# A change to a kernel

A Trainium2 kernel in raw Bass. Each change is traced through the code before it is run; then its result is given, and at the end why.

## The inputs

From the reference program:

~~~python
D_MODEL = 1024
BATCH = 1
SEQ = 256
DEPTH = 2
CHUNK = 64
Q_BLOCK = 128
N_A_LAYERS = DEPTH // 2
N_B_LAYERS = DEPTH - N_A_LAYERS
EPS = 1e-6
NEG = -1e30
A_HEADS = 16
A_HEAD_DIM = D_MODEL // A_HEADS
IDX_HEADS = 8
IDX_DIM = 64
TOPK_MAX = 256
A_IN_COLS = A_HEADS * A_HEAD_DIM + 2 * A_HEAD_DIM + IDX_HEADS * IDX_DIM + IDX_DIM + IDX_HEADS
N_BUCKETS = 32
MAX_DISTANCE = 128
B_HEADS = 16
QK_NOPE = 64
QK_ROPE = 32
QK_DIM = QK_NOPE + QK_ROPE
V_DIM = 64
KV_LORA = 256
Q_LORA = 384
ROPE_THETA = 10000.0
D_FF = 4 * D_MODEL
DEPTH_2 = 1
MLSTM_HEADS = 4
MLSTM_HEAD_DIM = D_MODEL // MLSTM_HEADS
MLSTM_WIDTH = MLSTM_HEADS * MLSTM_HEAD_DIM
MLSTM_CONV = 4
MLSTM_CHUNK = 128
ATTN_GROUPS = ((128, 1), (512, 4), (2048, 16))
ATTN_HEADS_PER_GROUP = 8
ATTN_HEAD_DIM = 64
ATTN_N_GROUPS = len(ATTN_GROUPS)
ATTN_HEADS = ATTN_N_GROUPS * ATTN_HEADS_PER_GROUP
ATTN_WIDTH = ATTN_HEADS * ATTN_HEAD_DIM
ATTN_OUT = ATTN_HEADS_PER_GROUP * ATTN_HEAD_DIM
ATTN_BLOCK = 128
def setup_inputs(seed=0):
    out = dict(first_inputs(seed))
    for name, value in second_inputs(seed + 1).items():
        if name != "x":
            out[name + "_2"] = value
    return out
def setup_inputs(seed=0):
    import zlib
    import numpy as np
    out = dict(_drawn_inputs(seed))
    spreads = {}
    factors = {'a_q_norm': 8.0,
     'a_k_norm': 8.0,
     'kv_norm': 8.0,
     'kv_lora_norm': 8.0,
     'k_norm': 8.0,
     'b_attn_norm': 8.0,
     'b_q_lora_norm': 8.0,
     'b_q_norm': 8.0,
     'norm_mix_g_2': 8.0,
     'conv_b_2': 200.0,
     'mlstm_norm_g_2': 47.006,
     'norm_ffn_g_2': 6.544,
     'rel_bias_2': 2.9,
     'norm_final_g_2': 20.171}
    for name, (base, spread) in spreads.items():
        noise = np.random.default_rng([zlib.crc32(name.encode()), seed]).standard_normal(out[name].shape)
        drawn = base * np.exp(spread * noise) if base else spread * noise
        out[name] = __import__('jax').numpy.asarray(drawn.astype(out[name].dtype))
    for name, factor in factors.items():
        out[name] = (out[name] * factor).astype(out[name].dtype)
    return out
~~~

## The kernel

This version passes the check below. Parts that the changes do not touch are left out, as marked.

~~~python
from contextlib import ExitStack
import math
import numpy as np
import concourse.bass as bass
from concourse import mybir
F32 = mybir.dt.float32
F32R = mybir.dt.float32r
BF16 = mybir.dt.bfloat16
ALU = mybir.AluOpType
ACT = mybir.ActivationFunctionType
AX = mybir.AxisListType.X
P = 128
SEQ = 256
NB = SEQ // P
D = 1024
KT = D // P
CHUNK = 64
EPS = 1e-6
# ... lines 19 to 24 left out
B_HEADS, NOPE, ROPE, V_DIM = 16, 64, 32, 64
QK_DIM = NOPE + ROPE
KV_LORA, Q_LORA = 256, 384
# ... lines 28 to 41 left out
N_RAW, N_SPLIT = 2, 3
SLOT = 2048
# ... lines 44 to 81 left out
def program(nc, t):
    ctx = ExitStack()
    def sb(name, shape, dt=F32):
        return ctx.enter_context(nc.sbuf_tensor(name, shape, dt))
    def sem(name):
        return ctx.enter_context(nc.semaphore(name))
    with ctx:
        sb("fill_front", [P, 96])
        raw = [sb(f"raw{i}", [P, SLOT]) for i in range(N_RAW)]
        whi = [sb(f"whi{i}", [P, SLOT], F32R) for i in range(N_SPLIT)]
        wlo = [sb(f"wlo{i}", [P, SLOT], F32R) for i in range(N_SPLIT)]
        hres = sb("hres", [P, NB, D])
# ... lines 94 to 96 left out
        landing = sb("landing", [P, 2 * SLOT])
# ... lines 98 to 114 left out
        down_raw = sb("down_raw", [P, 3072])
        with nc.sbuf_tensor("arena", [P, 20480], F32) as arena:
# ... lines 117 to 121 left out
        skew_a = nc.dram_tensor("skew_a", (16, P, SEQ), F32, kind="Internal")
        skew_c = nc.dram_tensor("skew_c", (24, P, SEQ), F32, kind="Internal")
        def area(at, *dims, rows=P):
            n = int(np.prod(dims))
            v = arena[0:rows, at:at + n]
            if len(dims) == 2:
                v = v.rearrange("p (a b) -> p a b", b=dims[1])
            if len(dims) == 3:
                v = v.rearrange("p (a b c) -> p a b c", b=dims[1], c=dims[2])
            return v
        junk = area(2048, NB, D)
        late_junk = area(18944, 512)
        b_junk = area(18432, 512)
        done = {}
        def plan(name, events):
            s = sem(name)
            for n, e in enumerate(events):
                assert e not in done, e
                done[e] = (s, n + 1)
            return s
        chunks = []
        def add(name, loads, n, lo="pool", down=None):
            chunks.append({"name": name, "loads": loads, "n": n, "lo": lo, "down": down})
            return len(chunks) - 1
        def kview(w):
# ... lines 147 to 158 left out
        for j in range(2):
            for half in range(2):
                add(f"q{j}{'ab'[half]}", [(0, 4, 512, 0, 512, w_in[:, 4 * half:4 * half + 4, A_Q + 512 * j:A_Q + 512 * j + 512])],
                    SLOT, "dve" if j == half == 0 else "pool")
        for j in range(4):
            rows(f"wo{j}", kview(t["a_w_o"][0]), 2 * j, 2, D, lo="dve" if j == 3 else "pool")
# ... lines 165 to 167 left out
        def mlp_chunks(i):
# ... lines 169 to 174 left out
            for x, (kind, j) in enumerate(seq):
# ... lines 176 to 178 left out
                else:
                    rows(f"mlp{i}.d{j}", down[i], 2 * j, 2, D, lo=lo)
# ... lines 181 to 189 left out
        cols("ukv0", wukv, 0, 1024, k=2, lo="dve")
        cols("ukv1", wukv, 1024, 1024, k=2)
        for j in range(1, 4):
            cols(f"uq{j}", wuq, 384 * j, 384, k=3)
        for j in range(4):
            rows(f"bo{j}", kview(t["b_w_o"][0]), 2 * j, 2, D)
        mlp_chunks(1)
        def halves_of(name, j, c0):
            for half in range(2):
                add(f"{name}{j}{'ab'[half]}", [(0, 4, 512, 0, 512, w_in2[:, 4 * half:4 * half + 4, c0 + 512 * j:c0 + 512 * j + 512])],
                    SLOT, "pool" if (name, j) == ("vm", 0) else "dve")
# ... lines 201 to 220 left out
        for j in range(4):
            rows(f"co{j}", kview(t["w_out_2"][0]), 2 * j, 2, D, lo="dve")
# ... lines 223 to 227 left out
            seq += [("g", p + 1), ("u", p + 1), ("d", p)]
        seq.append(("d", NF - 1))
        for x, (kind, j) in enumerate(seq):
            lo = "pool" if x < 2 else "dve"
            if kind == "d":
                rows(f"ffn.d{j}", wd, 2 * j, 2, D, down=(2, j))
            else:
                cols(f"ffn.{kind}{j}", wg if kind == "g" else wu, STEP * j, STEP, lo=lo)
        NC = len(chunks)
# ... lines 237 to 245 stand in the diff
        prev_raw, prev_split = [None] * NC, [None] * NC
        last_raw, last_split = {}, {}
        n_ring, at_split, turn_of = 0, N_SPLIT - 1, None
        for c in range(NC):
            chunk = chunks[c]
# ... lines 251 to 257 stand in the diff
                if name == "ffn.g0":
                    turn_of = at_split + 1
                if name.startswith("ffn."):
                    j = int(name[5:])
                    at_split = (turn_of + ((0 if j == 0 else 2) if name[4] == "g" else (j + 1) % 2)) % N_SPLIT
                else:
                    at_split = (at_split + 1) % N_SPLIT
                split_of[c] = at_split
                prev_split[c] = last_split.get(at_split)
                last_split[at_split] = c
                low_n[chunk["lo"]] += 1
                low[c] = low_n[chunk["lo"]]
            prev_raw[c] = last_raw.get(raw_of[c])
            last_raw[raw_of[c]] = c
            count[raw_of[c]] += 16 * len(chunk["loads"])
            landed[c] = count[raw_of[c]]
        chunk_done = {}
        step_sem = sem("chunk_read")
# ... lines 276 to 280 left out
        full_sem = [sem(f"bank{b}_full") for b in range(8)]
        read_sem = [sem(f"bank{b}_read") for b in range(8)]
# ... lines 283 to 288 left out
        plan("norm_mean_ready", [f"{n}.ms{b}" for n in norms for b in range(2) if n not in ("A", "M0", "B", "M1")])
# ... lines 290 to 293 left out
        HI = sem("activation_high_ready")
# ... lines 295 to 307 left out
        s_const = sem("constants_landed")
        s_ident = sem("identity_landed")
        s_first = sem("first_weights_landed")
        plan("first_weights_high_ready", ["A.first"])
        s_vrow_pool = sem("vectors_landed_by_gpsimd")
        s_ones = sem("vector_rows_cleared")
        s_gain = sem("first_gain_landed")
        s_tab_const = sem("table_constants_landed")
        s_x = [sem(f"x_landed{b}") for b in range(NB)]
        s_tab = sem("tables_stored")
        s_skew = sem("bias_rows_shifted")
        s_toep_a = sem("bias_landed_a")
        s_toep = [sem(f"bias_landed{i}") for i in range(2)]
        s_out = sem("output_stored")
        s_fing = sem("final_gain_landed")
        act_step = sem("act_step")
        dve_step = sem("dve_step")
        pool_step = sem("pool_step")
        plan("constants_cast", ["cast"])
        plan("ones_written", ["ones"])
        plan("a_input_mean_ready", ["A.ms"])
# ... lines 329 to 332 left out
        plan("a_mean_ready", ["A.k.ms", "A.q.ms0", "A.q.ms1"])
# ... lines 334 to 347 left out
        plan("key_latent_summed", ["B.ckd"])
# ... lines 349 to 353 left out
        plan("query_sums_ready", [f"B.q.ms{j}" for j in (0, 3)])
# ... lines 355 to 386 left out
        up_full, half_done = sem("mlp_up_full"), sem("mlp_half_copied")
        sum_done = sem("mlp_halves_summed")
        sq_done, hhi_done, hlo_done = sem("mlp_square_done"), sem("mlp_high_done"), sem("mlp_low_done")
        down_done = sem("mlp_down_done")
        gu_full, silu_done = sem("ffn_gate_up_full"), sem("ffn_silu_done")
        gate_scaled = sem("ffn_gate_scaled")
        down_steps = {2: NF}
        hidden_step = sem("hidden_sums_step")
        hidden_high, hidden_low = sem("hidden_high_ready"), sem("hidden_low_ready")
        down_sum = sem("down_weight_sums_step")
        down_high_raw, down_high_sum = sem("down_weight_high_ready"), sem("down_sum_high_ready")
        down_low_raw, down_low_sum = sem("down_weight_low_ready"), sem("down_sum_low_ready")
        seven_done = sem("down_seven_read")
# ... lines 400 to 408 left out
        A = {"q": area(0, NB, 1024), "sq": area(2048, NB, 1024), "qT": area(4096, KT, SEQ),
             "qiT": area(6144, 4, SEQ), "kiT": area(7168, SEQ), "kvw": area(7424, NB, 200),
             "kid": area(7824, NB, 128), "kdup": area(8080, NB, 128), "kT": area(8336, SEQ),
             "score": area(8592, NB, SEQ), "P": area(9104, 4, 384), "PT": area(10640, 2, 384),
             "o": area(12304, 4, 512), "toep": area(14352, 16, SEQ)}
        vrows = area(14352, 2, P)
        lrow_a, lrow_c = area(14608, 512, rows=16), area(19472, 512, rows=24)
        one_hot_a, one_hot_c = area(15632, 512, rows=32), area(18448, 512, rows=32)
        off_c = area(18960, 512, rows=24)
        casts = area(19984, 2, P)
        relb = area(20240, 64, rows=32)
        half_buf, sum_buf, sqr_buf = area(4096, 2, 512), area(5120, 512), area(5632, 512)
        B = {"k": area(0, NB, 2048), "q": area(4096, NB, 2048), "v": area(8192, NB, 1024),
             "kT": area(10240, 16, SEQ), "qT": area(14336, 16, SEQ), "ckv": area(18432, NB, 288),
             "R": area(19008, NB, 2 * ROPE), "Ra": area(19136, NB, 2 * ROPE), "Rb": area(19264, NB, 2 * ROPE),
             "lsq": area(19392, 288), "zsq": area(10240, 3, SEQ), "ksq": area(16384, 2 * NB, 512), "qsq": area(19680, NB, 384), "lastsq": area(17408, NB, 384),
             "P": area(4096, 4, 384), "PT": area(6144, 2, 384), "o": area(0, 4, 512)}
        C = {"qa": area(0, 12, SEQ), "ka": area(3072, 12, SEQ), "qk": area(6144, 16, SEQ),
             "vm": area(10240, NB * M_HEADS, 257), "so": area(12296, NB, 1024),
             "hm": area(14344, NB, 1024),
             "acc": area(14344, 2, SEQ), "toep": area(16392, 2, GROUPS * SEQ),
             "gT": area(16392, 2, SEQ, rows=M_HEADS), "g": area(16904, 4, SEQ, rows=M_HEADS),
             "E": area(17928, 2, 384), "ST": area(19080, 2, 384),
             "va": area(6144, NB, 1536), "gate": area(10240, 16, SEQ), "P": area(17928, 2, 1152),
             "PT0": area(14344, 2, 768), "PT1": area(9216, 2, 384), "rd": area(15880, SEQ), "y": area(16136, SEQ),
             "junk": area(19464, SEQ),
             "pa": area(0, KT, SEQ), "m": area(2048, 2, 2 * SEQ)}
        neg_row = area(16904 + 2 * SEQ, SEQ + P, rows=M_HEADS)
        ones4 = area(18184, SEQ, rows=M_HEADS)
        down_hi = [down_split[:, 7168 * j:7168 * j + 3584] for j in range(2)]
# ... lines 439 to 445 stand in the diff
        hidden_lo = [xB_flat[:, 2048 * j + 1024:2048 * j + 2048] for j in range(2)]
        gate_buf, rs_row = area(18432, 512), area(18944, SEQ)
        fin_g = area(19456, D)
        fin = area(10240, NB, D)
        seven = {"M1": (4, 1, 0), "M2": (3, 3, 2), "M3": (2, 7, 1), "M4": (1, 2, 6),
                 "M5": (5, 4, 3), "M6": (6, 5, 5), "M7": (7, 6, 4)}
        SEVEN = ("M1", "M6", "M7", "M5", "M2", "M3", "M4")
        ss4, sd, rs, ms = st[:, 314:318], st[:, 2:4], st[:, 4:6], st[:, 0:2]
        spare = st[:, 320:321]
# ... lines 455 to 465 left out
        ckd, ckroot, cks = st[:, 480:484], st[:, 484:488], st[:, 488:490]
        rmean, kbase, qbase, csum = st[:, 490:492], st[:, 492:494], st[:, 494:496], st[:, 310:312]
# ... lines 468 to 479 left out
        const_loads = [(relb[:, 16:40], t["rel_bias_2"]), (one_hot_c, t["c_one_c"]), (off_c, t["c_off_c"]),
                       (casts[:, 0, :], t["c_chunk_mask"]), (casts[:, 1, :], t["c_later"]),
                       (pick_row[:, :], t["c_pick"]), (rope[:, :, :], t["c_rope"]),
                       (ropeg[:, :], t["k_norm"][NOPE:QK_DIM].partition_broadcast(P)), (turn_tab[:, :], t["c_turn"]),
# ... lines 484 to 494 left out
        vrow_loads += [(vrows[V_BK:V_BK + 1, 0, 0:NOPE], t["k_norm"][0:NOPE].unsqueeze(0)),
                       (vrows[V_BQ:V_BQ + 1, 0, 0:QK_DIM], t["b_q_norm"]),
                       (vrows[V_BQ:V_BQ + 1, 0, QK_DIM:P], t["b_q_norm"][:, NOPE:QK_DIM]),
# ... lines 498 to 504 left out
        def _(pe):
# ... lines 506 to 555 left out
            def down_products(c, xh, xl, start, stop, closing, skip=False, banks=(0, 1, 2, 3), quarters=(0, 1, 2, 3)):
                hi, lo = slot(c, 2, D)
# ... lines 558 to 566 left out
            def open_residual(tag):
                for b in range(4):
                    open_bank(f"{tag}.res{b}", res_banks.get(tag, (0, 1, 2, 3))[b])
            def residual_step(tag, j, x, ready, quarters=(0, 1, 2, 3)):
# ... lines 571 to 574 left out
                ins = down_products(c, lambda k, blk: x[:, 0, 2 * j + k, blk * P:blk * P + P],
                                    lambda k, blk: x[:, 1, 2 * j + k, blk * P:blk * P + P],
                                    j == 0, j == 3, names if j == 3 else None,
                                    banks=res_banks.get(tag, (0, 1, 2, 3)), quarters=quarters)
# ... lines 579 to 651 left out
            def seven_products(s, p, order, loop=None, start=False, closing=None, part=None):
                def count(at):
                    return along([at(x) for x in loop[0]], loop[1]) if loop else at(p)
                if part in (None, 0):
                    pe.wait_ge(down_low_raw, count(lambda x: whole_count(s, x)))
                    pe.wait_ge(down_low_sum, count(lambda x: sums_count(s, x)))
                    pe.wait_ge(hidden_low, count(lambda x: whole_count(s, x)))
# ... lines 659 to 667 left out
            def four_products(s, n):
# ... lines 669 to 671 left out
                wh, wl = [w[p % 2][:, 0:2 * D].rearrange("p (k n) -> p k n", n=D) for w in (down_hi, down_lo)]
# ... lines 673 to 972 left out
            def queries_b(j, banks, between=None):
                c = index[f"uq{j}"]
                hi, lo = slot(c, 3, 384)
                weights(c)
                for blk, b in enumerate(banks):
                    out = open_bank(f"uq{j}.{blk}", b)
                    for k in range(3):
                        ins = three(out[:, 0:384], cqT[:, 0, k, blk * P:blk * P + P], cqT[:, 1, k, blk * P:blk * P + P],
                                    hi[:, k, :], lo[:, k, :], k == 0, k == 2)
                    close_bank(ins, f"uq{j}.{blk}")
                    if between and blk == 0:
                        between()
                chunk_done[c] = full[f"uq{j}.1"]
# ... lines 986 to 1006 left out
            def keys_turned(us, banks):
                pe.wait_ge(*read[f"ukv{us[0] // 4}.3"])
                pe.wait_ge(*done[f"B.kr{us[0] // 4}"])
                for u, b in zip(us, banks):
                    heads_turned("k", u, b)
            def queries_turned(us, banks):
                for u, b in zip(us, banks):
                    wait_read(f"uq{u // 2}.1")
                    heads_turned("q", u, b)
            for nt in range(3):
                pe.wait_ge(*done[f"B.z{nt}.lo"])
            queries_b(0, (4, 5), latent_turned)
            for nt in range(3):
                wait_read(f"B.z{nt}")
            out = open_bank("B.zz", 2)
            for blk in range(NB):
                for nt in range(3):
                    ins = nc.tensor.matmul(out[:, blk:blk + 1], B["zsq"][:, nt, blk * P:blk * P + P], ones_sq[:, 0:1],
                                           start=nt == 0, stop=nt == 2)
            close_bank(ins, "B.zz")
            for k in range(2):
                wait_read(f"B.cT{k}")
            keys_values(0, (3, 6, 7, 2))
# ... lines 1030 to 1038 stand in the diff
            queries_turned((2, 3), (3, 6))
            queries_turned((4, 5), (0, 1))
            def logits_b(h):
                if h % 2 == 0:
                    wait_read(f"B.qT{h // 2}")
                    wait_read(f"B.kT{h // 2}")
                out = open_bank(f"B.h{h}.S", logit_bank[h % 4])
                for blk, c0, w in ((0, 0, 128), (1, 128, 256)):
                    nc.tensor.matmul(out[:, c0:c0 + w], B["qT"][:, h, blk * P:blk * P + P],
                                     B["kT"][:, h, 0:w], start=True, stop=False, skip_group_check=True)
# ... lines 1049 to 1051 left out
            def between_b(i):
                if i == 1:
                    queries_turned((6, 7), (6, 7))
# ... lines 1055 to 1272 left out
            def ffn_turn(p, loop=None, closing=None, cut_at=3):
                def count(at):
                    return along([at(x) for x in loop[0]], loop[1]) if loop else at(p)
                wide_step(f"g{p + 1}", 0, count(lambda x: low[index[f"ffn.g{x + 1}"]]), (hidden_step, count(free_up)))
                seven_products(2, p, SEVEN[:cut_at], loop, False, closing, 0)
                wide_step(f"u{p + 1}", 0, count(lambda x: low[index[f"ffn.u{x + 1}"]]),
                          (gate_scaled, count(lambda x: x + 2)))
# ... lines 1280 to 1289 left out
        def _(sp):
            for b in range(NB):
                sp.dma_start(hres[:, b, :], t["x"][0, b * P:b * P + P, :]).then_inc(s_x[b], 16)
            def load(c):
                for off, k, n, col, w, src in chunks[c]["loads"]:
                    dst = raw_bufs[raw_of[c]][:, off:off + k * n].rearrange("p (k n) -> p k n", n=n)
                    sp.dma_start(dst[:, :, col:col + w], src).then_inc(raw_sem[raw_of[c]], 16)
# ... lines 1297 to 1304 left out
            def static(c):
                if c in started:
                    return
                started.add(c)
                if chunks[c]["down"] == (2, 0):
                    sp.wait_ge(*full["pb1.1"])
                if chunks[c]["down"] == (2, 1):
                    sp.wait_ge(*done["C.m3.lo"])
                if prev_raw[c] is not None:
                    freed([c])
                load(c)
            def ring(cs, view, row0, is_down, r):
# ... lines 1317 to 1320 left out
                dst = raw_bufs[raw_of[c]]
                if is_down:
                    src = view[:, bass.ds(r * (2 * dj) + 2 * j0, 2), :]
                    dst = dst.rearrange("p (k n) -> p k n", n=D)
# ... lines 1325 to 1327 left out
                sp.dma_start(dst, src).then_inc(raw_sem[raw_of[c]], 16)
# ... lines 1329 to 1331 left out
            static(0)
            for dst, src in tab_loads:
                sp.dma_start(dst, src).then_inc(s_tab_const, 16)
            static(1)
            c = 2
            while c < NC:
                name = chunks[c]["name"]
                if name in ("mlp0.u0", "mlp1.u0"):
                    i = int(name[3])
                    for x in range(c, c + 7):
                        static(x)
# ... lines 1343 to 1348 left out
                    static(c + 31)
                    c += 32
                elif name == "ffn.g0":
                    static(index["ffn.d0"])
                    for x in range(3):
                        for kind in ("gu", "gud", "gu")[x]:
                            static(index[f"ffn.{kind}{x}"])
                    with sp.Fori(0, 4) as r:
                        for q in range(2):
                            for kind, view, first in (("d", wd, 2), ("g", wg, 3), ("u", wu, 3)):
                                js = [first + 2 * y + q for y in range(4)]
                                ring([index[f"ffn.{kind}{j}"] for j in js], view, js, kind == "d", r)
# ... lines 1361 to 1366 stand in the diff
                    c += 1
                    if name == "q1b":
                        for dst, src in const_loads:
                            sp.dma_start(dst, src).then_inc(s_const, 16)
            sp.wait_ge(*full["co.res3"])
            sp.dma_start(fin_g, t["norm_final_g_2"].partition_broadcast(P)).then_inc(s_fing, 16)
            for b, half in ((0, 0), (0, 1), (1, 0)):
                sp.wait_ge(*done[f"Z.out{b}{half}"])
                sp.dma_start(t["out"][0, b * P:b * P + P, 512 * half:512 * half + 512],
# ... lines 1376 to 1378 left out
        def _(pool):
# ... lines 1380 to 1383 left out
            def run(ins, then=None):
                if then is None:
                    n_pool[0] += 1
                    then = (pool_step, n_pool[0])
                ins.then_inc(then[0], 1)
                pool.wait_ge(*then)
# ... lines 1390 to 1414 left out
            def square_queries(j):
                for blk in range(NB):
# ... lines 1417 to 1419 left out
                    q = B["q"][:, blk, 512 * j:512 * j + 512].rearrange("p (h d) -> p h d", d=P)[:, :, 0:QK_DIM]
                    run(T(B["qsq"][:, blk, :].rearrange("p (h d) -> p h d", d=QK_DIM), q, q, ALU.mult), done[f"B.qsq{j}{blk}"])
# ... lines 1422 to 1427 left out
            for c in range(NC):
# ... lines 1429 to 1432 left out
                if chunks[c]["name"] == "ukv1":
                    rotate_key()
                if chunks[c]["name"] == "uq1":
# ... lines 1436 to 1447 left out
                for at in range(0, n, step):
                    ins = T(wlo[split_of[c]][:, at:at + step], raw_bufs[raw_of[c]][:, at:at + step],
# ... lines 1450 to 1457 left out
        def _(act):
            n_act = [0]
            def run(out, in_, func, then=None, **kw):
                ins = nc.scalar.activation(out, in_, func, **kw)
                if then is None:
                    n_act[0] += 1
                    then = (act_step, n_act[0])
                ins.then_inc(then[0], 1)
                act.wait_ge(*then)
            next_split = [0]
            def split_one(c, landed_value, done_pair):
                act.wait_ge(raw_sem[raw_of[c]], landed_value)
# ... lines 1470 to 1472 left out
                nc.scalar.activation(whi[split_of[c]][:, 0:n], raw_bufs[raw_of[c]][:, 0:n], ACT.Copy).then_inc(hi_sem, 1)
            def split_static(c):
                split_one(c, landed[c], None if prev_split[c] is None else chunk_done[prev_split[c]])
            def down_high(s, p, loop=None, parts=("raw", "sum")):
                def count(at):
                    return along([at(x) for x in loop[0]], loop[1]) if loop else at(p)
                c = down_chunk(s, p)
                if p == down_steps[s] - 1:
                    act.wait_ge(raw_sem[raw_of[c]], landed[c])
                    act.wait_ge(seven_done, sums_count(s, p - 2))
                    nc.scalar.activation(down_hi[p % 2][:, 0:SLOT], raw_bufs[raw_of[c]], ACT.Copy).then_inc(down_high_raw, 1)
                    return
                if "raw" in parts:
                    act.wait_ge(raw_sem[raw_of[c]], count(lambda x: landed[down_chunk(s, x)]))
                    if p >= 2:
                        act.wait_ge(seven_done, count(lambda x: sums_count(s, x - 2)))
                    nc.scalar.activation(down_hi[p % 2][:, 0:1536], raw_bufs[raw_of[c]][:, 512:SLOT],
                                         ACT.Copy).then_inc(down_high_raw, 1)
                if "sum" in parts:
                    act.wait_ge(down_sum, count(lambda x: 3 * sums_count(s, x)))
                    nc.scalar.activation(down_hi[p % 2][:, 1536:3584], wsum.rearrange("p a n -> p (a n)"),
                                         ACT.Copy).then_inc(down_high_sum, 1)
            def hidden_copy(s, p, loop=None):
                def count(at):
                    return along([at(x) for x in loop[0]], loop[1]) if loop else at(p)
                last = p == down_steps[s] - 1
                act.wait_ge(hidden_step, count(lambda x: hidden_count(s, x, 1 if last else 4)))
                if p >= 2:
                    act.wait_ge(seven_done, count(lambda x: sums_count(s, x - 2)))
# ... lines 1502 to 1506 left out
            def split_to(name_or_index):
                last = index[name_or_index] if isinstance(name_or_index, str) else name_or_index
                while next_split[0] <= min(last, NC - 1):
                    c = next_split[0]
                    if not chunks[c]["down"]:
                        split_static(c)
                    next_split[0] += 1
            def ahead(name):
                split_to(index[name] + 2)
# ... lines 1516 to 1525 left out
            def final_norm():
                run(spare, ident[:, 0:1], ACT.Sqrt)
                for b in range(NB):
# ... lines 1529 to 1532 left out
                    act.wait_ge(*done[f"Z.ms{b}"])
                    run(sd[:, b:b + 1], ss4[:, 2 * b:2 * b + 1], ACT.Sqrt, done[f"Z.sd{b}"],
                        bias=ms[:, b:b + 1], scale=1.0 / D)
                act.wait_ge(*done["Z.rs1"])
                run(fin[:, 1, 512:D], fin[:, 1, 512:D], ACT.Copy, done["Z.out11"], scale=rs[:, 1:2])
                act.dma_start(t["out"][0, P:SEQ, 512:D], fin[:, 1, 512:D]).then_inc(s_out, 16)
            def late_norm(n, tag, behind_high=None):
# ... lines 1540 to 1547 left out
                if behind_high is not None:
                    split_to(behind_high)
# ... lines 1550 to 1556 left out
            def mlp(i):
                n = f"M{i}"
                c0, b0 = first_of[f"mlp{i}"], i * NM
                split_to(c0 + 1)
# ... lines 1561 to 1571 left out
                def static(p):
                    a = c0 + 1 + 2 * p
                    step(b0 + p + 1, b0 + p + 1, p % 2, p % 3,
                         [(c, landed[c], chunk_done[prev_split[c]]) for c in (a + 1, a + 2)] if p < NM - 1 else None)
                for p in range(3):
                    static(p)
                with act.Fori(0, 2) as r:
                    for q in range(6):
                        ps_ = [3 + 6 * y + q for y in range(2)]
                        splits = []
                        for w in (1, 2):
                            cs = [c0 + 1 + 2 * p + w for p in ps_]
                            assert len({chunk_done[prev_split[c]][0] for c in cs}) == 1
                            splits.append((cs[0], along([landed[c] for c in cs], r),
# ... lines 1586 to 1589 left out
                static(NM - 1)
# ... lines 1591 to 1610 left out
            act.wait_ge(raw_sem[0], landed[0])
            nc.scalar.activation(whi[0][:, 800:1600], raw[0][:, 800:1600], ACT.Copy).then_inc(hi_sem, 1)
            next_split[0] = 1
            split_to("qi0")
# ... lines 1615 to 1620 left out
            act.wait_ge(*done["A.ms"])
            run(sd, ms, ACT.Sqrt, done["A.sd"])
            split_to("q0a")
            act.wait_ge(s_tab, 16)
            shift_rows(tab_a, skew_a, 16)
            act.wait_ge(*done["A.k.ms"])
# ... lines 1627 to 1638 left out
            split_to("q0b")
# ... lines 1640 to 1644 left out
            split_to("q1a")
            act.wait_ge(s_skew, 16)
            act.dma_start(A["toep"], skew_a.ap().rearrange("h p s -> p h s")).then_inc(s_toep_a, 16)
            split_to("q1b")
# ... lines 1649 to 1656 left out
            def query_root(j):
                act.wait_ge(*done[f"A.q.ms{j}"])
# ... lines 1659 to 1668 left out
            split_to("wo0")
# ... lines 1670 to 1677 left out
            def heads(L, tag, between, behind=0):
                split_at = {"A": {6: 1, 10: 2}, "B": {2: 0, 5: 1, 9: 2}}[L]
                for h in range(16):
                    between(h)
                    if h in split_at:
                        split_to(f"{tag}{split_at[h]}")
# ... lines 1684 to 1697 left out
                split_to(f"{tag}3")
# ... lines 1699 to 1711 left out
            split_to("dqb")
            run(spare, ident[:, 0:1], ACT.Sqrt)
            split_to("dkva")
            for g, (x, v) in enumerate(((xB, V_B), (xA, V_KV))):
                for k in range(KT):
# ... lines 1717 to 1725 left out
                    if g and k == 3:
                        split_to("dkvb")
# ... lines 1728 to 1735 left out
            def input_square(b):
                for i in (2 * b, 2 * b + 1):
                    run(b_junk, hres[:, b, (i % 2) * 512:(i % 2) * 512 + 512],
                        ACT.Square, done[f"B.ss{b}"] if i % 2 else None, accum_out=ss4[:, i:i + 1])
            def copy_queries(j, blk):
                act.wait_ge(*full[f"uq{j}.{blk}"])
                src = psum[:, bank[f"uq{j}.{blk}"], 0:384].rearrange("p (h d) -> p h d", d=QK_DIM)
                q = B["q"][:, blk, 512 * j:512 * j + 512].rearrange("p (h d) -> p h d", d=P)
                if j == 3:
                    run(B["lastsq"][:, blk, :], psum[:, bank[f"uq{j}.{blk}"], 0:384], ACT.Square, done[f"B.qsq3{blk}"])
                run(q[:, :, 0:QK_DIM], src, ACT.Copy)
                run(q[:, :, QK_DIM:P], src[:, :, NOPE:QK_DIM], ACT.Copy, read[f"uq{j}.{blk}"])
# ... lines 1748 to 1755 left out
            def key_root(g):
                act.wait_ge(*done[f"B.k.ms{g}"])
                v = khd[:, 16 * g:16 * g + 16]
                run(v, v, ACT.Sqrt, done[f"B.k.sd{g}"])
            def query_root_b(j):
                act.wait_ge(*done[f"B.q.ms{j}"])
                v = hd.rearrange("p (a h) -> p a h", h=16)[:, :, 4 * j:4 * j + 4]
                run(v, v, ACT.Sqrt, done[f"B.q.sd{j}"])
            def keys_turned(u):
                act.wait_ge(*full[f"B.kT{u}"])
                run(B["kT"][:, 2 * u:2 * u + 2, :], bank_view(f"B.kT{u}", B["kT"][:, 0:2, :]), ACT.Copy, read[f"B.kT{u}"],
                    scale=vec(V_BK))
            for nt in range(3):
                latent_high(nt)
# ... lines 1770 to 1781 stand in the diff
            split_to("ukv1")
            act.wait_ge(*done["B.ckd"])
            run(ckroot, ckd, ACT.Sqrt, done["B.ckroot"])
            copy_queries(0, 0)
            copy_queries(0, 1)
            split_to("uq1")
            act.wait_ge(*done["B.cks"])
            for i in range(4):
                keys_values(0, i)
            key_root(0)
            keys_values(1, 0)
# ... lines 1793 to 1807 stand in the diff
                keys_turned(u)
            act.wait_ge(*done["B.q.ms3"])
            v = hd.rearrange("p (a h) -> p a h", h=16)[:, :, 4:16]
            run(v, v, ACT.Sqrt, done["B.q.sd3"])
            keys_turned(7)
            run(spare, ident[:, 0:1], ACT.Exp)
            heads("B", "bo", lambda h: None, 2)
            mlp(1)
            split_to(index["vm0a"] + 1)
            run(spare, ident[:, 0:1], ACT.Sqrt)
            late_norm("C", "M1")
            for b in range(NB):
                act.wait_ge(*done[f"C.ms{b}"])
                run(sd[:, b:b + 1], ms[:, b:b + 1], ACT.Sqrt, done[f"C.sd{b}"])
            split_to("vm1a")
# ... lines 1823 to 1838 left out
            split_to("qm1")
            for c in range(8):
                at = index["qm0"] + 2 * c
                split_to(at + 3)
# ... lines 1843 to 1846 left out
                if c < 7:
                    split_to(at + 4)
# ... lines 1849 to 1859 left out
            split_to("qa0")
# ... lines 1861 to 1923 left out
            for i in range(4):
                at = index["g0"] + 2 * i
                split_to(at + 2)
# ... lines 1927 to 1935 left out
                split_to(at + 3)
            merge_gate(2)
            merge_gate(3)
            split_to("pa2")
            out_high_c(3)
            split_to("pb1")
# ... lines 1942 to 1946 left out
            split_to("co3")
            c0 = first_of["ffn"]
            down_high(2, 0, None, ("raw",))
            split_to(c0)
            down_high(2, 0, None, ("sum",))
            split_to(c0 + 1)
            late_norm("F", "co", c0 + 2)
            for b in range(NB):
                act.wait_ge(*done[f"F.ms{b}"])
                run(sd[:, b:b + 1], ms[:, b:b + 1], ACT.Sqrt, done[f"F.sd{b}"])
            split_to(c0 + 3)
            act.wait_ge(*full["F.rs"])
            run(rs_row, psum[:, bank["F.rs"], 0:SEQ], ACT.Copy, read["F.rs"])
            def count(at, p, loop):
# ... lines 1961 to 1963 left out
            def gate_silu(p, loop=None):
                act.wait_ge(gate_scaled, count(lambda x: x + 1, p, loop))
                nc.scalar.activation(gate_buf, gate_buf, ACT.Silu).then_inc(silu_done, 1)
            def split_loop(cs, r):
                pairs = [chunk_done[prev_split[c]] for c in cs]
                split_one(cs[0], along([landed[c] for c in cs], r), (pairs[0][0], along([v for _, v in pairs], r)))
# ... lines 1970 to 1996 left out
        def _(dve):
            n_dve = [0]
            V = nc.vector
            def run(ins, then=None):
                if then is None:
                    n_dve[0] += 1
                    then = (dve_step, n_dve[0])
                ins.then_inc(then[0], 1)
                dve.wait_ge(*then)
            def bk(name, c0, c1, rows_=P):
                return psum[0:rows_, bank[name], c0:c1]
            def low_part(c, hi_value=None):
                dve.wait_ge(hi_sem, high[c] if hi_value is None else hi_value)
                n = chunks[c]["n"]
                V.tensor_tensor(wlo[split_of[c]][:, 0:n], raw_bufs[raw_of[c]][:, 0:n], f(whi[split_of[c]][:, 0:n]),
                                ALU.subtract).then_inc(lo_sem["dve"], 1)
            def low_of(name):
                low_part(index[name])
# ... lines 2015 to 2025 left out
            def weight_sums(s, p, loop=None):
# ... lines 2027 to 2031 left out
                at = [landed[down_chunk(s, x)] for x in (loop[0] if loop else (p,))]
                dve.wait_ge(raw_sem[raw_of[c]], along(at, loop[1]) if loop else at[0])
                b = raw_bufs[raw_of[c]].rearrange("p (a n) -> p a n", n=512)
# ... lines 2035 to 2042 left out
            def raw_low(s, p, loop=None):
                at = [whole_count(s, x) for x in (loop[0] if loop else (p,))]
                dve.wait_ge(down_high_raw, along(at, loop[1]) if loop else at[0])
                a, n = (0, SLOT) if p == down_steps[s] - 1 else (512, 1536)
                V.tensor_tensor(down_lo[p % 2][:, 0:n], raw_bufs[N_RAW + p % 2][:, a:a + n], f(down_hi[p % 2][:, 0:n]),
# ... lines 2048 to 2081 left out
            def mean_square(n, b):
                dve.wait_ge(*done[f"{n}.ss{b}"])
                run(V.tensor_tensor(ms[:, b:b + 1], ss4[:, 2 * b:2 * b + 1], ss4[:, 2 * b + 1:2 * b + 2], ALU.add))
                run(V.tensor_scalar(ms[:, b:b + 1], ms[:, b:b + 1], 1.0 / D, EPS, ALU.mult, ALU.add),
                    done[f"{n}.ms{b}"] if n in ("C", "F") else None)
            def late_norm(n, tag, behind_low=None):
# ... lines 2088 to 2104 left out
                for b in range(NB):
                    if n != "F":
                        mean_square(n, b)
                    if n in ("C", "F"):
                        dve.wait_ge(*done[f"{n}.sd{b}"])
                        run(V.reciprocal(late_scale[:, b:b + 1], sd[:, b:b + 1]))
                        run(V.tensor_scalar(scales[:, b, :], ident[:, :], late_scale[:, b:b + 1], None, ALU.mult),
                            done[f"{n}.dg{b}"])
                    else:
                        run(V.reciprocal(late_scale[:, b:b + 1], ms[:, b:b + 1]))
            def final_norm():
                def mean(b):
                    dve.wait_ge(*done[f"Z.ss{b}"])
                    run(V.tensor_scalar(ms[:, b:b + 1], ss4[:, 2 * b + 1:2 * b + 2], 1.0 / D, EPS, ALU.mult, ALU.add),
                        done[f"Z.ms{b}"])
                def factor(b):
                    dve.wait_ge(*done[f"Z.sd{b}"])
                    run(V.reciprocal(rs[:, b:b + 1], sd[:, b:b + 1]), done["Z.rs1"] if b else None)
# ... lines 2123 to 2134 left out
                run(V.tensor_tensor(fin[:, 1, 512:D], hres[:, 1, 512:D], fin_g[:, 512:D], ALU.mult))
# ... lines 2136 to 2142 left out
            def mlp(i, before_it):
# ... lines 2144 to 2161 left out
                def static(p):
                    a = c0 + 1 + 2 * p
                    step(b0 + p + 1, b0 + p + 1, b0 + p if b0 + p else None, p % 2, p % 3, [(c, high[c]) for c in (a + 1, a + 2)] if p < NM - 1 else None)
                for p in range(3):
                    static(p)
# ... lines 2167 to 2172 left out
                static(NM - 1)
# ... lines 2174 to 2182 left out
            low_of("kvwi")
            low_of("qi0")
# ... lines 2185 to 2188 left out
            run(V.tensor_tensor(ms, ss4[:, 0::2], ss4[:, 1::2], ALU.add))
            run(V.tensor_scalar(ms, ms, 1.0 / D, EPS, ALU.mult, ALU.add), done["A.ms"])
            dve.wait_ge(*done["A.sd"])
            run(V.reciprocal(rs, sd), done["A.rs"])
            low_of("qi1")
# ... lines 2194 to 2206 left out
            run(V.tensor_scalar(hd[:, 0:2], hs[:, 0:2], 1.0 / A_DIM, EPS, ALU.mult, ALU.add), done["A.k.ms"])
            low_of("q0a")
            dve.wait_ge(*done["A.k.sd"])
            run(V.reciprocal(hr[:, 0:2], hd[:, 0:2]))
# ... lines 2211 to 2233 left out
            def query_mean(j):
                run(V.tensor_scalar(halves(hd, j), halves(hs, j), 1.0, A_DIM * EPS, ALU.mult, ALU.add), done[f"A.q.ms{j}"])
            def query_factor(j):
                dve.wait_ge(*done[f"A.q.sd{j}"])
                run(V.reciprocal(halves(hr, j), halves(hd, j)), done[f"A.q.rs{j}"])
# ... lines 2239 to 2255 left out
            def normed_out(L, g):
                S = A if L == "A" else B
                dve.wait_ge(*full[f"{L}.o{g}"])
                run(V.reciprocal(rden[:, g * 8:g * 8 + 8], den[:, g * 8:g * 8 + 8]))
# ... lines 2260 to 2267 left out
            def heads(L, row_min, between):
# ... lines 2269 to 2282 left out
                if L == "A":
                    low_of("wo3")
# ... lines 2285 to 2312 left out
            low_of("dqa")
# ... lines 2314 to 2319 left out
                    V.scalar_tensor_tensor(x[:, 1, k, :], psum[:, late_bank["B"][b], at:at + 256], vec(v + k),
                                           f(x[:, 0, k, :]), ALU.mult, ALU.subtract).then_inc(
                        (done[f"B.{'qk'[g]}lo{k}"] if g == 0 or k % 4 < 2 else read[f"B.xT{b}"])[0], 1)
            ckvT = xC[:, 0:1024].rearrange("p (s k n) -> p s k n", s=2, k=2)
            cqT = xC[:, 1024:2560].rearrange("p (s k n) -> p s k n", s=2, k=3)
            def latent_low(nt):
                dve.wait_ge(*done[f"B.z{nt}.hi"])
                run(V.scalar_tensor_tensor(cqT[:, 1, nt, :], bk(f"B.z{nt}", 0, SEQ), vec(V_LQ + nt), f(cqT[:, 0, nt, :]),
                                           ALU.mult, ALU.subtract), done[f"B.z{nt}.lo"])
            def input_mean(b):
                dve.wait_ge(*done[f"B.ss{b}"])
                run(V.tensor_tensor(ms[:, b:b + 1], ss4[:, 2 * b:2 * b + 1], ss4[:, 2 * b + 1:2 * b + 2], ALU.add))
# ... lines 2332 to 2343 stand in the diff
                    src = bk(f"B.dkv{blk}", c0, c1)
# ... lines 2345 to 2357 stand in the diff
            run(V.tensor_scalar(kbase, kbase, QK_DIM * EPS, None, ALU.add))
            run(V.tensor_tensor(kbase, kbase, ckd[:, 0:2], ALU.mult))
            dve.wait_ge(*full["B.zz"])
            run(V.scalar_tensor_tensor(qbase, bk("B.zz", 0, 2), EPS * QK_DIM / Q_LORA, qbase, ALU.mult, ALU.add), read["B.zz"])
            def query_sums(j):
                for blk in range(NB):
                    dve.wait_ge(*done[f"B.qsq{j}{blk}"])
                    c = blk * 16 + 4 * j
                    run(V.tensor_reduce(hs[:, c:c + 4], B["lastsq" if j == 3 else "qsq"][:, blk, :].rearrange("p (h d) -> p h d", d=QK_DIM),
                                        AX, ALU.add), done[f"B.qsum{j}{blk}"])
            def query_means(j, n=1):
                for blk in range(NB):
                    c = blk * 16 + 4 * j
                    run(V.tensor_scalar(hd[:, c:c + 4 * n], hs[:, c:c + 4 * n], qbase[:, blk:blk + 1], None, ALU.add),
                        done[f"B.q.ms{j + n - 1}"] if blk else None)
            def query_factor_b(j, n=1):
                dve.wait_ge(*done[f"B.q.sd{j + n - 1}"])
                a, b = [v.rearrange("p (a h) -> p a h", h=16)[:, :, 4 * j:4 * j + 4 * n] for v in (hr, hd)]
                run(V.reciprocal(a, b))
            def key_sums(g):
                for blk in range(NB):
# ... lines 2379 to 2382 left out
                    run(V.tensor_scalar(khd[:, c:c + 8], khs[:, c:c + 8], kbase[:, blk:blk + 1], 1.0 / QK_DIM,
                                        ALU.add, ALU.mult), done[f"B.k.ms{g}"] if blk else None)
            def key_scale(g):
                dve.wait_ge(*done[f"B.k.sd{g}"])
                v = slice(16 * g, 16 * g + 16)
                run(V.reciprocal(khr[:, v], khd[:, v]))
# ... lines 2389 to 2398 left out
            def queries_turned(u):
                dve.wait_ge(*full[f"B.qT{u}"])
                run(V.tensor_tensor(B["qT"][:, 2 * u:2 * u + 2, :], bk(f"B.qT{u}", 0, 512).rearrange("p (a b) -> p a b", b=SEQ),
                                    turn_tab[:, :].unsqueeze(1).to_broadcast([P, 2, SEQ]), ALU.mult), read[f"B.qT{u}"])
# ... lines 2403 to 2409 left out
            def between_b(h):
                if h == 0:
                    queries_turned(5)
                if h == 1:
                    queries_turned(6)
                    queries_turned(7)
# ... lines 2416 to 2422 left out
            queries_turned(0)
            queries_turned(1)
# ... lines 2425 to 2428 left out
            queries_turned(2)
            queries_turned(3)
# ... lines 2431 to 2433 left out
            queries_turned(4)
# ... lines 2435 to 2510 left out
            def mlstm(h):
# ... lines 2512 to 2516 left out
                for blk in range(NB):
# ... lines 2518 to 2522 left out
                    run(V.reciprocal(mrec[:, c:c + 1], mden[:, c:c + 1]), done[f"C.rec{h}"] if blk else None)
# ... lines 2524 to 2528 left out
            run(V.tensor_scalar(mrstd, mvar, 1.0 / 256, EPS, ALU.mult, ALU.add), done["C.hms"])
            low_to(index["ka3"])
            dve.wait_ge(*done["C.hsd"])
            run(V.reciprocal(mvar, mrstd))
# ... lines 2533 to 2583 left out
            def out_normed(i):
                dve.wait_ge(*full[f"C.y{i}"])
                run(V.reciprocal(C["rd"], bk(f"C.y{i}", SEQ, 512)))
# ... lines 2587 to 2642 left out
            def count(at, p, loop):
# ... lines 2644 to 2646 left out
            def gate_scale(p, loop=None):
                dve.wait_ge(gu_full, count(lambda x: 2 * x + 1, p, loop))
# ... lines 2649 to 2651 left out
            def product(p, loop=None):
                dve.wait_ge(gu_full, count(lambda x: 2 * x + 2, p, loop))
                dve.wait_ge(silu_done, count(lambda x: x + 1, p, loop))
                if p:
                    dve.wait_ge(hidden_low, count(lambda x: whole_count(2, x - 1), p, loop))
                V.tensor_tensor(hidden[:, 0:512], psum[:, (6, 7)[p] if p < 2 else 0, :], gate_buf,
                                ALU.mult).then_inc(hidden_step, 1)
                dve.wait_ge(hidden_step, count(lambda x: hidden_count(2, x, 1), p, loop))
# ... lines 2660 to 2703 left out
def kernel(**inputs):
# ... lines 2705 to 2713 left out
    tensors["out"] = nc.dram_tensor("out_0", (1, SEQ, D), F32, kind="ExternalOutput").ap()
# ... lines 2715 to 2717 left out
~~~

## The check

Each version is built for the chip and then run in the instruction-level simulator with its race detector on. The run must end, and the outputs must be finite and agree with the reference within bounds. A version can fail by a data race, a semaphore race, a deadlock, NaN or inf, wrong values, a read of memory that it has not written, or a refusal by the build. The simulator fills memory that was never written with NaN and refuses most reads of bytes that still belong to an earlier tile. The race detector takes semaphore waits and drains, with what follows from them, as order. Queue order serves between TensorE's matmuls and transposes, except in the row-tile case below; on another engine it does not order a compute instruction's write after an earlier compute instruction's read, whatever the distance. It also counts as data races, when nothing orders them, two engines on one PSUM bank and 32-partition quadrant, reads included; two matmuls from different row tiles of one tiling mode into one bank and quadrant; and two Pool instructions in which different Q7 cores both read or both write the same 16 partitions, the cores being counted from each operand's start partition. A wait on an engine's compute instruction covers its earlier compute instructions. Most reads of SBUF or PSUM bytes last written under another tensor's name are refused, padding included.

## Change 1, to the kernel above

~~~diff
--- before.py
+++ after.py
@@ -237,9 +237,11 @@
         index = {c["name"]: n for n, c in enumerate(chunks)}
         raw_sem = [sem(f"weights_landed{i}") for i in range(N_RAW)] + [sem(f"down_weights_landed{i}") for i in range(2)]
         raw_sem += [sem(f"first_weights_landed{i}") for i in range(3)]
+        raw_sem += [sem(f"latent_weights_landed{i}") for i in range(3)]
         hi_sem = sem("weight_high_ready")
         lo_sem = {"pool": sem("weight_low_ready_pool"), "dve": sem("weight_low_ready_dve")}
-        landed, count = [0] * NC, [0] * (N_RAW + 5)
+        landed, count = [0] * NC, [0] * (N_RAW + 8)
+        latent_raws = {"ukv0": 7, "ukv1": 8, "uq1": 9}
         first_raws = (0, 1, 4, 5, 6, 0, 1, 4, 5, 6, 4)
         low, low_n = [0] * NC, {"pool": 0, "dve": 0}
         high, raw_of, split_of = [0] * NC, [0] * NC, [None] * NC
@@ -251,7 +253,7 @@
             if chunk["down"]:
                 raw_of[c] = N_RAW + chunk["down"][1] % 2
             else:
-                raw_of[c] = first_raws[c] if c < len(first_raws) else n_ring % N_RAW
+                raw_of[c] = first_raws[c] if c < len(first_raws) else latent_raws.get(chunk["name"], n_ring % N_RAW)
                 n_ring += 1
                 high[c] = n_ring
                 name = chunk["name"]
@@ -439,7 +441,8 @@
         down_lo = [down_split[:, 7168 * j + 3584:7168 * j + 7168] for j in range(2)]
         wsum = area(14336, 4, 512)
         raw_bufs = [raw[0][:, :], raw[1][:, :], down_raw[:, 0:SLOT], area(16384, SLOT),
-                    landing[:, 0:SLOT], landing[:, SLOT:2 * SLOT], down_raw[:, 0:SLOT]]
+                    landing[:, 0:SLOT], landing[:, SLOT:2 * SLOT], down_raw[:, 0:SLOT],
+                    area(11008, SLOT), area(13056, SLOT), area(15104, 1152)]
         hidden = down_raw[:, SLOT:SLOT + 1024]
         xB_flat = xB[:, :, :, :].rearrange("p s k n -> p (s k n)")
         hidden_hi = [xB_flat[:, 2048 * j:2048 * j + 1024] for j in range(2)]
@@ -1030,9 +1033,9 @@
             keys_values(1, (0, 1, 4, 5))
             queries_b(1, (3, 6))
             keys_turned((0, 1), (7, 2))
+            queries_b(2, (3, 6))
             keys_turned((2, 3), (0, 1))
-            queries_b(2, (4, 5))
-            queries_turned((0, 1), (3, 6))
+            queries_turned((0, 1), (4, 5))
             queries_b(3, (7, 2))
             keys_turned((4, 5), (0, 1))
             keys_turned((6, 7), (4, 5))
@@ -1361,6 +1364,9 @@
                     static(NC - 1)
                     c = NC
                 else:
+                    if name == "dqa":
+                        for x in latent_raws:
+                            static(index[x])
                     static(c)
                     if name == "co3":
                         static(index["ffn.d0"])
@@ -1770,12 +1776,12 @@
             split_to("uq0")
             for nt in range(3):
                 latent_square(nt)
-            for b in range(NB):
-                input_square(b)
+            split_to("ukv0")
+            input_square(0)
             for blk in range(NB):
                 act.wait_ge(*full[f"B.dkv{blk}"])
                 run(B["ckv"][:, blk, :], psum[:, bank[f"B.dkv{blk}"], 0:288], ACT.Copy, done[f"B.ckv{blk}"])
-            split_to("ukv0")
+            input_square(1)
             for k in range(2):
                 act.wait_ge(*full[f"B.cT{k}"])
                 run(ckvT[:, 0, k, :], psum[:, bank[f"B.cT{k}"], 0:SEQ], ACT.Copy, done[f"B.cT{k}.hi"], scale=vec(V_LKV + k))
@@ -1793,15 +1799,17 @@
             split_to("uq2")
             for i in range(1, 4):
                 keys_values(1, i)
+            copy_queries(1, 0)
             key_root(1)
             split_to("uq3")
-            copy_queries(1, 0)
             copy_queries(1, 1)
-            for u in range(4):
-                keys_turned(u)
-            query_root_b(0)
+            keys_turned(0)
+            keys_turned(1)
             copy_queries(2, 0)
             copy_queries(2, 1)
+            keys_turned(2)
+            keys_turned(3)
+            query_root_b(0)
             copy_queries(3, 0)
             copy_queries(3, 1)
             for u in range(4, 7):
@@ -2332,12 +2340,7 @@
             low_of("dkvb")
             for nt in range(3):
                 latent_low(nt)
-            for b in range(NB):
-                input_mean(b)
-            run(V.tensor_scalar(ms, ms, 1.0 / D, EPS, ALU.mult, ALU.add))
-            run(V.reciprocal(rmean, ms))
-            run(V.tensor_scalar(qbase, ms, EPS * QK_DIM * EPS, None, ALU.mult))
-            run(V.tensor_scalar(ckd[:, 0:2], ms, EPS, None, ALU.mult))
+            low_of("ukv0")
             for blk in range(NB):
                 dve.wait_ge(*done[f"B.ckv{blk}"])
                 for c0, c1, sums in ((0, KV_LORA, csum), (KV_LORA, 288, krs)):
@@ -2345,13 +2348,18 @@
                     run(V.tensor_tensor_reduce(out=B["lsq"][:, c0:c1], in0=src, in1=B["ckv"][:, blk, c0:c1], scale=1.0, scalar=0.0, op0=ALU.mult,
                                                op1=ALU.add, accum_out=sums[:, blk:blk + 1]),
                         read[f"B.dkv{blk}"] if c0 else None)
-            run(V.scalar_tensor_tensor(ckd[:, 0:2], csum, 1.0 / KV_LORA, ckd[:, 0:2], ALU.mult, ALU.add))
-            run(V.tensor_tensor(ckd[:, 2:4], ckd[:, 0:2], rmean, ALU.mult), done["B.ckd"])
-            low_of("ukv0")
             for k in range(2):
                 dve.wait_ge(*done[f"B.cT{k}.hi"])
                 run(V.scalar_tensor_tensor(ckvT[:, 1, k, :], bk(f"B.cT{k}", 0, SEQ), vec(V_LKV + k), f(ckvT[:, 0, k, :]),
                                            ALU.mult, ALU.subtract), read[f"B.cT{k}"])
+            for b in range(NB):
+                input_mean(b)
+            run(V.tensor_scalar(ms, ms, 1.0 / D, EPS, ALU.mult, ALU.add))
+            run(V.reciprocal(rmean, ms))
+            run(V.tensor_scalar(qbase, ms, EPS * QK_DIM * EPS, None, ALU.mult))
+            run(V.tensor_scalar(ckd[:, 0:2], ms, EPS, None, ALU.mult))
+            run(V.scalar_tensor_tensor(ckd[:, 0:2], csum, 1.0 / KV_LORA, ckd[:, 0:2], ALU.mult, ALU.add))
+            run(V.tensor_tensor(ckd[:, 2:4], ckd[:, 0:2], rmean, ALU.mult), done["B.ckd"])
             dve.wait_ge(*done["B.ckroot"])
             run(V.reciprocal(cks, ckroot[:, 0:2]), done["B.cks"])
             run(V.tensor_tensor(kbase, krs, rmean, ALU.mult))
~~~

### Trace

1. Hunks in order.
 - Three `latent_weights_landed` semaphores are added, `count` grows to `N_RAW + 8`, and `latent_raws` maps ukv0, ukv1 and uq1 to buffers 7, 8 and 9.
 - `raw_of` uses that map for chunks past the first eleven.
 - `raw_bufs` gains arena columns 11008..13056, 13056..15104 and 15104..16256.
 - On the tensor queue, `queries_b(2)` moves ahead of `keys_turned((2, 3))` and takes banks (3, 6). `queries_turned((0, 1))` takes (4, 5).
 - On the sync queue, the three latent chunks are loaded when the loop reaches "dqa".
 - On the scalar queue, `split_to("ukv0")` moves up, and the two `input_square` calls are parted so that the second follows the `ckv` copies.
 - On the scalar queue, `copy_queries`, `keys_turned` and `query_root_b(0)` are reordered.
 - On the vector queue, `low_of("ukv0")` moves up, and `input_mean` with the `ms`/`qbase`/`ckd` arithmetic moves below the `ckvT` low parts.

2. Index sizes. `raw_sem` has 2 + 2 + 3 + 3 = 10 entries, `count` has 2 + 8 = 10, and `raw_bufs` has 10. The down buffers stay at `N_RAW + p % 2`, that is 2 and 3. A ukv chunk is 2·1024 = 2048 columns, which is `SLOT`. A uq chunk is 3·384 = 1152, so the third buffer ends at 16256. All three fit. The total number of semaphores cannot be formed from the printed lines.

3. Is the early load into the arena ordered after older users of columns 11008..16256? `prev_raw` is None for buffers 7 to 9, so `static` waits on nothing of its own. The overlapping older views are `A["PT"]` (10640..11408), `A["o"]` (12304..14352) and `A["toep"]` (from 14352). The sync queue has already passed the mlp0 loads, whose `if prev_raw[c] is not None: freed([c])` waits on late mlp0 splits. Such a split needs `chunk_done[prev_split[c]]`, a tensor-engine product issued after the first layer's attention. The body of `freed` is left out, but its role is plain from the ring. `wsum` (14336..16384) also overlaps, yet the chunks with `down` that use it are confined to the last block by `down_steps = {2: NF}`. No fault shows here.

4. Do second-layer writers hit the latent buffers too early? `B["zsq"]` is 10240 + 768 = 11008, ending exactly where buffer 7 begins. `B["kT"]` for u = 1 covers 10752..11264, inside buffer 7. Its writer runs `act.wait_ge(*full[f"B.kT{u}"])`. The tensor engine reaches those turns only after `keys_values` has consumed ukv0, whose weight wait stands for the high and low reads. The scalar engine's own split read is covered by the completion waits in `run`. `B["qT"]` for u = 1 covers 14848..15360 and meets buffers 8 and 9. The vector engine writes it after `full["B.qT1"]`, later on the tensor queue than `keys_values(1, ...)` and `queries_b(1, ...)`. These overlaps are ordered.

5. Bank order and possible cycles. `queries_b(2, (3, 6))` needs uq1's results read from banks 3 and 6. The scalar queue does `copy_queries(1, 0)` and `copy_queries(1, 1)` before `keys_turned(0)`, while the tensor engine has `keys_turned((0, 1), (7, 2))` already issued in between. `split_to("uq3")` needs the split slot of ukv1, three weight chunks earlier, whose products precede all of this. Then `copy_queries(2, ...)` precedes `keys_turned(2)`, matching the tensor order. `queries_turned((0, 1), (4, 5))` uses the banks of `ukv1.2` and `ukv1.3`, emptied by the vector engine's `key_scale(1)`, and `keys_turned((6, 7), (4, 5))` waits for the vector engine's read. No cycle appears.

6. Does moving `input_mean` make a cycle? The vector engine now waits for `B.cT{k}.hi` before producing `B.ckd`. The scalar queue produces `B.cT{k}.hi` first, then waits on `B.ckd` after `split_to("ukv1")`. `B.ss1` comes after the `ckv` copies and before the cT copies, so it is available. This closes.

7. Scratch used by the parted `input_square`. It writes `run(b_junk, hres[:, b, ...], ACT.Square, ...)` with `b_junk = area(18432, 512)`, which is arena columns 18432..18944. The copy destination is `"ckv": area(18432, NB, 288)`, columns 18432..19008: block 0 is 18432..18720 and block 1 is 18720..19008. The two views share 512 columns.
 - Before the change, both squares ran first and the `ckv` copies then overwrote the scratch.
 - Now the order is `input_square(0)`, copy of block 0, copy of block 1, `input_square(1)`. The last call writes 18432..18944 twice, for i = 2 and i = 3, over all of block 0 and 224 of the 288 columns of block 1.

8. Is there a wait between the vector engine's read of `ckv` and that overwrite? The reader is `V.tensor_tensor_reduce(... in0=src, in1=B["ckv"][:, blk, c0:c1] ...)` after `dve.wait_ge(*done[f"B.ckv{blk}"])`. That orders the copy before the read only. On the scalar side, `input_square(1)` has no wait except each `run`'s wait on its own completion. The copy just before it waits on `full["B.dkv1"]`, a tensor-engine event that cannot depend on the later vector reads of `ckv`. The vector engine signals the read through `read[f"B.dkv{blk}"]`, which the scalar queue does not await here. The Trainium skill's overview states that engines run in parallel and order only through semaphores, and that unsynchronised access to one memory is a hazard. The write and the read are therefore unordered.

9. What would the values be? The vector engine does `low_of("ukv0")` and then four reductions, each with its completion wait. The scalar engine starts the squares at once after the second copy. If a square lands first, `csum` becomes the sum of dkv times squared residuals, which is finite but wrong. The race exists whichever side wins.

10. Weighing. The parted square is the one fault found, and its conflicting lines are all printed. The detector would report the unordered write and read of columns 18432..18944 before any output is compared, so a data race ranks ahead of wrong values. The latent buffers and the bank reorder look sound. The forecast is a failure by a data race between the scalar engine's `b_junk` write and the vector engine's `ckv` read.

Verdict before the run: it fails with a data race (chance of passing: 4 in 100).

### Result

The version failed with a data race.

~~~text
RaceCondition: Single-core race (core 0)
WRITE(arena) without proper synchronization with prior op READ(arena) which is DVE instruction #310, but this WRITE is only synchronized with DVE instructions through #308.
Prior Instruction I-9417 : DVE TENSOR_TENSOR_REDUCE wait:S[key_latent_copied]>=1 out=[dt.float32@arena_set+19392:[[20480, 128], [1, 256]], dt.float32@st_set+310:[[496, 128], [1, 1]]] in=[dt.float32@psum_set+1536:[[4096, 128], [1, 256]], dt.float32@arena_set+18432:[[20480, 128], [1, 256]], 0, 1] isa_opcode=174 verify=True op_name=TENSOR_TENSOR_REDUCE rd1_en=True subdim=0 shape=CustomDveShape.TTSS imm2=0.0 row=2 perf_max=0 stateful=False 
Current Instruction I-7658 : ACT Activation wait:S[key_latent_copied]>=2 out=[dt.float32@arena_set+18432:[[20480, 128], [1, 512]], dt.float32@st_set+316:[[496, 128], [1, 1]]] in=[dt.float32@hres_set+1024:[[2048, 128], [1, 512]], 0, 1, 0] func=ActivationFunctionType.Square  update:S[act_step]++1
~~~

## Trying a fix

Steps 7 and 8 found it: ACT's Square at arena 18432 (I-7658) races DVE #310, the reduction at 18432; ACT is ordered only through #308. Other engines likely read `ckv` too, so the scratch must leave it. Columns 17920..18432 are idle then.

~~~diff
--- before.py
+++ after.py
@@ -1742,5 +1742,5 @@
             def input_square(b):
                 for i in (2 * b, 2 * b + 1):
-                    run(b_junk, hres[:, b, (i % 2) * 512:(i % 2) * 512 + 512],
+                    run(area(17920, 512), hres[:, b, (i % 2) * 512:(i % 2) * 512 + 512],
                         ACT.Square, done[f"B.ss{b}"] if i % 2 else None, accum_out=ss4[:, i:i + 1])
             def copy_queries(j, blk):
~~~

The scratch no longer meets `ckv`, and it ends above buffer 9's 16256. The first layer's `toep` is likely finished with these columns. Later `ksq` and `qT` writers need key products, hence `B.cT{k}.hi`, which the scalar queue signals after `input_square(1)`; `lastsq` is written later by the same engine with waits. No count or allocation changes. The main risks are a user of these columns in left-out lines and a second fault in the reordered banks. Chance of passing: 78 in 100.

The patched version passed the check.

The pass confirms that the `b_junk` range was the fault: with the squares at columns 17920 to 18432, clear of `ckv` (18432 to 19008), the reported race is gone; it was not run on a chip. The patch cures the fault, adds no wait and gives up no part of the change. That engines besides the vector engine read `ckv`, and that these columns were idle, rested in part on left-out lines.

## Why change 1 failed

The rule rests on the code and the message: a scratch write needs its bytes dead for every engine, and a wait on the writer's own completion says nothing of another engine's read. The Trainium skill's architecture page says that engines run in parallel and meet only through semaphores.

In the passing kernel both squares stood before the copies on the ACT queue, each `run` waiting for completion, so the scratch was dead before `ckv` filled it.

A chip could read squares in place of latents, corrupting `csum` and, through columns 256 to 288 of block 0, `krs` (not run).

The trace in hindsight. Steps 7 and 8 decided it, and both hold: the 512 shared columns, with 224 of block 1's 288, and the missing wait on the vector engine's read. One detail is off: step 4 puts 10752 to 11264 "inside buffer 7", which begins at 11008, so only 11008 to 11264 lies in it. Step 3 leaned on `freed`, whose body is left out, and listed only some older views: `vrows`, `lrow_a` and `one_hot_a` also lie in the buffers' columns. Step 4 likewise named only u = 1 for both turned views. For `B["qT"]`, u = 0 (14336 to 14848) also meets buffer 8, and u = 2 and 3 (15360 to 16384) meet buffer 9; for `B["kT"]`, u = 2 to 7 (11264 to 14336) meet buffers 7 and 8. The patched version keeps the latent buffers and the bank reorder, so those doubts are settled for the simulator only. Step 9's wrong values remain not run.

To carry over. When an instruction that writes throwaway output is moved past others on its queue, compare its scratch range with every view live at the new place, and look for an order, by a wait or an explicit drain, direct or through other engines, after the last read and the last write of those bytes by each other engine and DMA and, off TensorE, by its own engine. The same holds when other instructions are moved past the scratch write.
